# A change to a kernel

A Trainium2 kernel in Tile. Each change is traced through the code before it is run; then its result is given, and at the end why.

## The inputs

From the reference program:

~~~python
D_MODEL = 1024
BATCH = 1
SEQ = 512
DEPTH = 1
HEAD_DIM = 64
V_DIM = 2 * HEAD_DIM
N_HEADS = D_MODEL // V_DIM
D_QK = 2 * N_HEADS * HEAD_DIM
D_V = N_HEADS * V_DIM
D_CONV = D_MODEL
CONV_WIDTH = 31
D_FF = 4 * D_MODEL
N_BRANCH = 2
N_MOD = 6
ROPE_THETA = 10000.0
Q_BLOCK = 128
EPS = 1e-6
D_IN = 2 * D_CONV + 2 * D_QK + D_V + N_BRANCH * D_MODEL
kernel_name = "hybrid_conformer_diffattn_block"
_first_inputs = setup_inputs
_narrow_inputs = setup_inputs
~~~

The reference program's inputs, by name, type and shape:

~~~text
x: float32 [1, 512, 1024]
c: float32 [1, 1024]
w_ada: float32 [1, 1024, 6144]
b_ada: float32 [1, 6144]
pre_norm1: float32 [1, 1024]
post_norm1: float32 [1, 1024]
w_in: float32 [1, 1024, 7168]
conv_w: float32 [1, 31, 1024]
conv_b: float32 [1, 1024]
conv_ln_g: float32 [1, 1024]
conv_ln_b: float32 [1, 1024]
conv_w_out: float32 [1, 1024, 1024]
conv_b_out: float32 [1, 1024]
lambda_q1: float32 [1, 64]
lambda_k1: float32 [1, 64]
lambda_q2: float32 [1, 64]
lambda_k2: float32 [1, 64]
head_norm: float32 [1, 128]
w_o: float32 [1, 1024, 1024]
pre_norm2: float32 [1, 1024]
post_norm2: float32 [1, 1024]
w_ff1: float32 [1, 1024, 4096]
w_ff2: float32 [1, 4096, 1024]
~~~

## The kernel

This version passes the check below.

~~~python
from contextlib import ExitStack
import numpy as np
import concourse.bass as bass
import concourse.tile as tile
from concourse import mybir
from concourse.masks import make_causal_mask, make_identity
from concourse._compat import with_exitstack
F32 = mybir.dt.float32
F32R = mybir.dt.float32r
BF16 = mybir.dt.bfloat16
AF = mybir.ActivationFunctionType
ALU = mybir.AluOpType
AX = mybir.AxisListType
P = 128
D = 1024
T = 512
KT = D // P
NTB = T // P
NH = 8
HD = 64
CW = 31
PAD = CW - 1
UW = 544
DFF = 4 * D
EPS = 1e-6
LAM_INIT = 0.2
NEG = -1e30
CFG = {'raw': 3, 'hi': 3, 'lo': 3, 'ahead': 1, 'araw': 1, 'qk': 10, 'vb': 3, 'plane': 5, 'dma_u': 3, 'dma_g': 1, 'dma_r': 3, 'dma_c': 0, 'dma_o': 0, 'dma_f1': 0, 'dma_f2': 0, 'dma_first': 1, 'r_u': 0.7, 'r_g': 0.45, 'r_p': 0.45, 'r_c': 0.4, 'd1': 2.6, 'd2': 1.0, 'd3': 1.0, 'evac': 200, 'mod_pe': ((0, 0), (0, 1)), 'wa': 6, 'f_dve': 1, 'wn': 1, 'tail': 2, 'co_att': 7, 'nsplit': 2, 'lag': 8, 'rope_dma': 1, 'ada_dma': 0, 'r_a': 0.15, 'rb': 1, 'tail0': 0, 'sc_dve': 1, 'deep': 1, 'alb': 2, 'h2_act': 0, 'fpre': 2, 'mod_wait': 1, 'pin_mod': 0, 'pin_aT': 0, 'pin_oT': 0, 'ada_rl': 0, 'av_copy': 1, 'nfore': 2, 'kfore': 4, 'wo_at': 5}
def r32(ap):
    return ap.bitcast(F32R)
def halves(n=2):
    return [slice(i * T, (i + 1) * T) for i in range(n)]
@with_exitstack
def block_kernel(ctx, tc, io, out):
    nc = tc.nc
    w_in, w_ada = io["w_in"][0], io["w_ada"][0]
    w_co, w_o, w_ff1, w_ff2 = io["conv_w_out"][0], io["w_o"][0], io["w_ff1"][0], io["w_ff2"][0]
    x_src = io["x"][0].rearrange("(b p) d -> b p d", p=P)
    out_v = out[0].rearrange("(b p) d -> b p d", p=P)
    const = ctx.enter_context(tc.tile_pool(name="const", bufs=1))
    planes = ctx.enter_context(tc.tile_pool(name="planes", bufs=1))
    wp = ctx.enter_context(tc.tile_pool(name="wp", bufs=1))
    tmp = ctx.enter_context(tc.tile_pool(name="tmp", bufs=1))
    ps = ctx.enter_context(tc.tile_pool(name="ps", bufs=1, space=bass.MemoryType.PSUM))
    def plane(name):
        return tmp.tile([P, T], F32, tag="plane", name=name, bufs=CFG["plane"])
    def small(name, n):
        return tmp.tile([P, n], F32, tag="small", name=name, bufs=16)
    def ps_proj(name):
        return ps.tile([P, T], F32, tag="pj", name=name, bufs=2)
    def ps_wide(name):
        return ps.tile([P, 2, T], F32, tag="s", name=name, bufs=2)
    def ps_t(name):
        return ps.tile([P, T], F32, tag="t", name=name)
    def ps_o(name):
        return ps.tile([P, T], F32, tag="o", name=name)
    p0_stack = ExitStack()
    p0 = p0_stack.enter_context(tc.tile_pool(name="p0", bufs=1))
    pa = p0.tile([P, P], F32, name="pa")
    pb = p0.tile([P, P], F32, name="pb")
    pc = p0.tile([8, P], F32, name="pc")
    nc.sync.dma_start(pc, io["c"].rearrange("o (r c) -> (o r) c", c=P))
    nc.scalar.dma_start(pa[0:48], io["b_ada"].rearrange("o (r c) -> (o r) c", c=P))
    nc.scalar.dma_start(pa[48:56], io["pre_norm1"].rearrange("o (r c) -> (o r) c", c=P))
    x_sb = p0.tile([P, NTB, D], F32, name="x_sb")
    ident = const.tile([P, P], F32, name="ident")
    make_identity(nc, ident)
    cs = const.tile([P, KT], F32, name="cs")
    pt = ps_t("c_t")
    nc.tensor.transpose(pt[:, 0:8], pc, ident[0:8, 0:8])
    silu = nc.scalar.activation(cs, pt[:, 0:8], AF.Silu)
    def load_wa(k0, n):
        was = []
        for base in (D, 0):
            wa = p0.tile([P, KT, CFG["wn"] * P], F32, tag="wa", name="wa", bufs=CFG["wa"])
            c0 = base + k0 * P
            nc.sync.dma_start(wa[:, :, 0:n], w_ada[:, c0:c0 + n].rearrange("(k p) c -> p k c", p=P))
            was.append(wa)
        return was
    wa_first = load_wa(0, P)
    for tb in range(NTB):
        nc.sync.dma_start(x_sb[:, tb], x_src[tb])
    one = const.tile([P, 1], F32, name="one")
    nc.vector.memset(one, 1.0)
    onesd = const.tile([P, P], F32, name="onesd")
    nc.vector.memset(onesd, 1.0 / D)
    mhalf = const.tile([P, 4], F32, name="mhalf")
    nc.vector.memset(mhalf, -0.5)
    epsc = const.tile([P, 1], F32, name="epsc")
    nc.vector.memset(epsc, EPS)
    identr = const.tile([P, P], F32, name="identr")
    maskr = const.tile([P, P], F32, name="maskr")
    pac = const.tile([P, 56], F32, name="pac")
    pbc = const.tile([P, 57], F32, name="pbc")
    bada1 = const.tile([P, 48], F32, name="bada1")
    cw = const.tile([P, KT, CW], F32, name="cw")
    s1, sh1, s2, sh2, g1, g2 = (const.tile([P, KT], F32, name=n) for n in ("s1", "sh1", "s2", "sh2", "g1", "g2"))
    hnc = const.tile([P, 1], F32, name="hnc")
    neglam = const.tile([P, 1], F32, name="neglam")
    bada = pac[:, 0:48]
    pre1 = pac[:, 48:56]
    conv_b, ln_g, ln_b, b_out, pre2, post1, post2 = (pbc[:, 8 * i:8 * i + 8] for i in range(7))
    def group(slot, name, width=T):
        w = UW if slot == "U" else T
        pairs = [None] * (KT // 2)
        def at(ct, sl=slice(0, width)):
            i = ct // 2
            if pairs[i] is None:
                pairs[i] = planes.tile([P, 2, w], F32, tag=f"{slot}{i}", name=f"{name}{i}")
            return pairs[i][:, ct % 2, sl]
        def pair(i):
            at(2 * i)
            return pairs[i]
        at.pair = pair
        return at
    U, ACC, GC, GA = group("U", "u", PAD + T), group("ACC", "acc"), group("GC", "gc"), group("GA", "ga")
    HH, HL = group("HH", "hh"), group("HL", "hl")
    def rstd_of(dst, ms):
        nc.gpsimd.tensor_scalar(ms[:, 0:1], ms[:, 0:1], ms[:, 1:2] if ms.shape[1] == 2 else 0.0, EPS, ALU.add, ALU.add)
        nc.gpsimd.tensor_tensor(dst, ms[:, 0:1], mhalf[:, 0:1], ALU.pow)
    nsplit = {}
    def sub_w(hi, lo, raw, kind):
        nc.scalar.copy(r32(hi), raw)
        n = nsplit[kind] = nsplit.get(kind, 0) + 1
        every = CFG.get("dma_" + kind, 0)
        if kind == "first" and n <= CFG["f_dve"]:
            every = 0
        if every == 1 or (every > 1 and n % every):
            nc.scalar.activation(r32(lo), raw, AF.Copy, scale=-1.0)
            nc.gpsimd.dma_start(r32(lo), raw, accum_op=ALU.add)
        else:
            vec.tensor_tensor(r32(lo), raw, hi, ALU.subtract)
    def raw_tile(shape, name):
        return wp.tile(shape, F32, tag="raw", name=f"raw_{name}", bufs=CFG["raw"])
    def split_w(raw, shape, name, kind):
        hi = wp.tile(shape, F32, tag="hi", name=f"hi_{name}", bufs=CFG["hi"])
        lo = wp.tile(shape, F32, tag="lo", name=f"lo_{name}", bufs=CFG["lo"])
        sub_w(hi, lo, raw, kind)
        return hi, lo
    def w_cols(w, col, name, kind):
        raw = raw_tile([P, KT, P], name)
        nc.sync.dma_start(raw, w[:, col:col + P].rearrange("(k p) c -> p k c", p=P))
        return split_w(raw, [P, KT, P], name, kind)
    def w_v(g, kk):
        raw = raw_tile([P, 4, 2 * P], "v")
        c0 = 4 * D + 2 * g * P
        nc.sync.dma_start(raw, w_in[kk * T:(kk + 1) * T, c0:c0 + 2 * P].rearrange("(k p) c -> p k c", p=P))
        return split_w(raw, [P, 4, 2 * P], "v", "r")
    def w_rows(w, k, name, kind):
        raw = raw_tile([P, D], name)
        nc.sync.dma_start(raw, w[k * P:(k + 1) * P])
        return split_w(raw, [P, D], name, kind)
    w_specs, w_ready = [], []
    def next_w():
        while w_specs and len(w_ready) <= CFG["ahead"]:
            fn, *args = w_specs.pop(0)
            w_ready.append(fn(*args))
        return w_ready.pop(0)
    plog = []
    def mm3(o, sh, sl, mh, ml, first, last):
        nc.tensor.matmul(o, r32(sh), r32(mh), start=first, stop=False)
        nc.tensor.matmul(o, r32(sh), r32(ml), start=False, stop=False)
        plog[:] = [nc.tensor.matmul(o, r32(sl), r32(mh), start=False, stop=last)]
    vlog = []
    class Front:
        def __getattr__(self, name):
            op = getattr(nc.vector, name)
            def call(*args, **kw):
                ins = op(*args, **kw)
                vlog.append(ins.ins if hasattr(ins, "ins") else ins)
                return ins
            return call
    class Beside:
        def __getattr__(self, name):
            op = getattr(nc.vector, name)
            def call(*args, **kw):
                lag = CFG["lag"]
                if lag < 0 or len(vlog) <= lag:
                    return op(*args, **kw)
                with tc.issue_after(vlog[-1 - lag]):
                    return op(*args, **kw)
            return call
    vec, bgv = Front(), Beside()
    def ins_of(ins):
        return ins.ins if hasattr(ins, "ins") else ins
    def behind(on=True):
        return tc.issue_after(ins_of(plog[-1])) if on and plog else ExitStack()
    clk = dict(t=0.0, bg=0.0, ada=0.0, rate=0.0, resume=0.0)
    att_q, bg_q, ada_q = [], [], []
    def tick(dt):
        clk["t"] += dt
        clk["bg"] += dt * clk["rate"]
        while bg_q and clk["bg"] >= 1.0:
            clk["bg"] -= 1.0
            if next(bg_q[0], "end") == "end":
                bg_q.pop(0)
        clk["ada"] += dt * CFG["r_a"]
        while ada_q and clk["ada"] >= 1.0:
            clk["ada"] -= 1.0
            if next(ada_q[0], "end") == "end":
                ada_q.pop(0)
        while att_q and clk["t"] >= clk["resume"]:
            d = next(att_q[0], None)
            if d is None:
                att_q.pop(0)
            else:
                clk["resume"] = clk["t"] + d
    def drain_att():
        while att_q:
            if next(att_q[0], None) is None:
                att_q.pop(0)
    def drain_bg(left=0):
        while ada_q and not left:
            if next(ada_q[0], "end") == "end":
                ada_q.pop(0)
        while len(bg_q) > left:
            if next(bg_q[0], "end") == "end":
                bg_q.pop(0)
    def proj(mh, ml, o):
        hi, lo = next_w()
        for k in range(KT):
            mm3(o, hi[:, k], lo[:, k], mh(k), ml(k), k == 0, k == KT - 1)
            tick(0.65)
    nfirst = 3
    for ct in range(nfirst, KT):
        w_specs += [(w_cols, w_in, ct * P, "ua", "u"), (w_cols, w_in, D + ct * P, "ub", "u")]
    for g in range(NH // 2):
        for c0 in (2 * D, 3 * D, 2 * D + T, 3 * D + T):
            w_specs.append((w_cols, w_in, c0 + g * P, "qk", "r"))
        w_specs += [(w_v, g, 0), (w_v, g, 1)]
        w_specs += [(w_cols, w_in, 6 * D + ct * P, "gate", "g") for ct in (2 * g, 2 * g + 1)]
    conv_gates = (4, 5, 6, 7, 0, 1, 2, 3)
    for ct in conv_gates:
        w_specs.append((w_cols, w_in, 5 * D + ct * P, "gate", "g"))
    for ct in range(KT):
        w_specs.append((w_cols, w_co, ct * P, "co", "c"))
    cwr = p0.tile([CW, D], F32, name="cwr")
    lamv = p0.tile([P, 4, HD], F32, name="lamv")
    pt = ps_t("pa_t")
    nc.tensor.transpose(pt[:, 0:56], pa[0:56], ident[0:56, 0:56])
    nc.vector.tensor_copy(pac, pt[:, 0:56])
    nc.vector.tensor_scalar(bada1, bada, 1.0, None, ALU.add)
    ssx = small("ssx", NTB)
    rsx = small("rsx", NTB)
    for tb in range(NTB):
        junk = p0.tile([P, D], BF16, tag="junk", name="junk")
        with tc.issue_after(silu.ins if hasattr(silu, "ins") else silu):
            nc.scalar.activation(junk, x_sb[:, tb], AF.Square, scale=D ** -0.5, accum_out=ssx[:, tb:tb + 1])
        rstd_of(rsx[:, tb:tb + 1], ssx[:, tb:tb + 1])
        nc.vector.tensor_scalar(x_sb[:, tb], x_sb[:, tb], rsx[:, tb:tb + 1], None, ALU.mult)
    grp_s = [ps_wide("g0"), ps_wide("g1")]
    grp = [ps_proj("g2"), ps_proj("g3"), grp_s[0][:, 0], grp_s[0][:, 1], grp_s[1][:, 0], grp_s[1][:, 1]]
    def first_chunk(k):
        raw = raw_tile([P, 2, nfirst * P], "f")
        rows = w_in[k * P:(k + 1) * P]
        nc.sync.dma_start(raw[:, 0], rows[:, 0:nfirst * P])
        nc.sync.dma_start(raw[:, 1], rows[:, D:D + nfirst * P])
        return split_w(raw, [P, 2, nfirst * P], "f", "first")
    for k0, nk in (((0, 1), (1, 1), (2, 2), (4, 2), (6, 2)) if CFG["wn"] == 2 else [(k, 1) for k in range(KT)]):
        n = nk * P
        was = load_wa(k0, n) if k0 else wa_first
        firsts = [first_chunk(k0 + j) for j in range(nk)]
        on_pe = [(k0, i) in CFG["mod_pe"] for i in range(2)]
        accs = [None if on_pe[i] else p0.tile([P, CFG["wn"] * P], F32, tag="acc", name="acc", bufs=4) for i in range(2)]
        for q in range(KT):
            for wa, acc in zip(was, accs):
                if acc is None:
                    continue
                if q == 0:
                    nc.vector.tensor_scalar(acc[:, 0:n], wa[:, 0, 0:n], cs[:, 0:1], None, ALU.mult)
                else:
                    nc.vector.scalar_tensor_tensor(acc[:, 0:n], wa[:, q, 0:n], cs[:, q:q + 1], acc[:, 0:n], ALU.mult, ALU.add)
        for j in range(nk):
            k = k0 + j
            po = ps_o("mod")
            js = slice(j * P, (j + 1) * P)
            for i in range(2):
                if on_pe[i]:
                    for q in range(KT):
                        nc.tensor.matmul(po[:, i:i + 1], was[i][:, q, js], cs[:, q:q + 1], start=q == 0, stop=q == KT - 1)
                else:
                    nc.tensor.matmul(po[:, i:i + 1], accs[i][:, js], one, start=True, stop=True)
            nc.vector.scalar_tensor_tensor(s1[:, k:k + 1], po[:, 0:1], bada1[:, 8 + k:9 + k], pre1[:, k:k + 1], ALU.add, ALU.mult)
            nc.vector.tensor_scalar(sh1[:, k:k + 1], po[:, 1:2], bada[:, k:k + 1], None, ALU.add)
            pt = ps_t("xT")
            for tb in range(NTB):
                nc.tensor.transpose(pt[:, tb * P:(tb + 1) * P], x_sb[:, tb, k * P:(k + 1) * P], ident)
            h = plane("h")
            nc.scalar.activation(r32(HH(k)), pt, AF.Identity, bias=sh1[:, k:k + 1], scale=s1[:, k:k + 1])
            nc.scalar.activation(h, pt, AF.Identity, bias=sh1[:, k:k + 1], scale=s1[:, k:k + 1])
            nc.vector.tensor_tensor(r32(HL(k)), h, HH(k), ALU.subtract)
            hi, lo = firsts[j]
            for i in range(2 * nfirst):
                sl = (slice(None), i % 2, slice((i // 2) * P, (i // 2 + 1) * P))
                mm3(grp[i], hi[sl], lo[sl], HH(k), HL(k), k == 0, k == KT - 1)
    for i, n in enumerate(("conv_b", "conv_ln_g", "conv_ln_b", "conv_b_out", "pre_norm2", "post_norm1", "post_norm2")):
        nc.sync.dma_start(pb[8 * i:8 * i + 8], io[n].rearrange("o (r c) -> (o r) c", c=P))
    nc.sync.dma_start(pb[56:57], io["head_norm"])
    nc.sync.dma_start(cwr, io["conv_w"][0])
    for i, n in enumerate(("lambda_q1", "lambda_q2", "lambda_k1", "lambda_k2")):
        nc.sync.dma_start(lamv[:, i], io[n][0].partition_broadcast(P))
    maskf = p0.tile([P, P], F32, name="maskf")
    make_causal_mask(nc, maskf, NEG)
    nc.vector.tensor_copy(r32(maskr), maskf)
    nc.vector.tensor_copy(r32(identr), ident)
    pt = ps_t("pb_t")
    nc.tensor.transpose(pt[:, 0:57], pb[0:57], ident[0:57, 0:57])
    nc.vector.tensor_copy(pbc, pt[:, 0:57])
    nc.vector.tensor_scalar(hnc, pbc[:, 56:57], (1.0 - LAM_INIT) * float(P) ** 0.5, None, ALU.mult)
    po = ps_o("cw_t")
    for ct in range(KT):
        nc.tensor.transpose(po[:, ct * CW:(ct + 1) * CW], cwr[:, ct * P:(ct + 1) * P], ident[0:CW, 0:CW])
    nc.vector.tensor_copy(cw, po[:, 0:KT * CW].rearrange("p (k c) -> p k c", c=CW))
    for i in range(KT // 2):
        nc.gpsimd.memset(U.pair(i)[:, :, 0:PAD], 0.0)
    lprod = p0.tile([P, 2, HD], F32, name="lprod")
    lsum = small("lsum", 2)
    nc.vector.tensor_tensor(lprod, lamv[:, 0:2], lamv[:, 2:4], ALU.mult)
    nc.vector.tensor_reduce(lsum, lprod, AX.X, ALU.add)
    lexp = small("lexp", 2)
    nc.scalar.activation(lexp, lsum, AF.Exp)
    nc.vector.tensor_tensor(neglam, lexp[:, 1:2], lexp[:, 0:1], ALU.subtract)
    nc.vector.tensor_scalar(neglam, neglam, -LAM_INIT, None, ALU.add)
    p0_stack.close()
    att_stack = ExitStack()
    ap_ = att_stack.enter_context(tc.tile_pool(name="att", bufs=1))
    cosT = ap_.tile([P, T], F32, name="cosT")
    sinT = ap_.tile([P, T], F32, name="sinT")
    nc.sync.dma_start(cosT, io["cos"])
    nc.sync.dma_start(sinT, io["sin"])
    u_done = [False] * KT
    def conv_steps():
        for c0 in range(0, KT, 2):
            for j in range(CW):
                for ct in (c0, c0 + 1):
                    while not u_done[ct]:
                        yield
                    src = U(ct, slice(j, j + T))
                    wcol = cw[:, ct, j:j + 1]
                    if j == 0:
                        nc.scalar.activation(ACC(ct), src, AF.Identity, bias=conv_b[:, ct:ct + 1], scale=wcol)
                    else:
                        bgv.scalar_tensor_tensor(ACC(ct), src, wcol, ACC(ct), ALU.mult, ALU.add)
                yield
    CH, CL = group("U", "ch"), group("ACC", "cl")
    def conv_norm():
        tot = plane("tot")
        bgv.tensor_tensor(tot, ACC(0), ACC(1), ALU.add)
        for ct in range(2, KT):
            bgv.tensor_tensor(tot, tot, ACC(ct), ALU.add)
            if ct % 2:
                yield
        mean = ap_.tile([P, T], F32, tag="rl", name="mean")
        pm = ps_t("mean")
        nc.tensor.matmul(pm, onesd, tot, start=True, stop=True)
        nc.scalar.copy(mean, pm)
        yield
        sqs = plane("sqs")
        for ct in range(KT):
            bgv.tensor_tensor(ACC(ct), ACC(ct), mean, ALU.subtract)
            if ct == 0:
                nc.scalar.activation(sqs, ACC(ct), AF.Square)
            else:
                sq = plane("sq")
                nc.scalar.activation(sq, ACC(ct), AF.Square)
                bgv.tensor_tensor(sqs, sqs, sq, ALU.add)
            yield
        pv = ps_t("var")
        nc.tensor.matmul(pv, onesd, sqs, start=True, stop=True)
        rl = ap_.tile([P, T], F32, tag="rl", name="rl")
        nc.scalar.activation(rl, pv, AF.Sqrt, bias=epsc)
        for i in range(4):
            bgv.reciprocal(rl[:, i * P:(i + 1) * P], rl[:, i * P:(i + 1) * P])
        yield
        for c0 in range(0, KT, 2):
            zs = [plane("z"), plane("z")]
            for ct, z in zip((c0, c0 + 1), zs):
                bgv.tensor_tensor(z, ACC(ct), rl, ALU.mult)
                nc.scalar.activation(z, z, AF.Silu, bias=ln_b[:, ct:ct + 1], scale=ln_g[:, ct:ct + 1])
            for ct, z in zip((c0, c0 + 1), zs):
                nc.scalar.copy(r32(CH(ct)), z)
                bgv.tensor_tensor(r32(CL(ct)), z, CH(ct), ALU.subtract)
            yield
    def ada_cols(base, half, dst):
        col = base * D + half * T
        if CFG["ada_dma"]:
            acc = wp.tile([P, T], F32, tag="ada", name="ada")
            for q in range(KT):
                raw = acc if q == 0 else wp.tile([P, T], F32, tag="araw", name="raw_a", bufs=CFG["araw"])
                nc.sync.dma_start(raw, w_ada[q * P:(q + 1) * P, col:col + T])
                nc.scalar.activation(raw, raw, AF.Copy, scale=cs[:, q:q + 1])
                if q:
                    nc.gpsimd.dma_start(acc, raw, accum_op=ALU.add)
                yield
        else:
            acc = plane("ada") if base == 5 or not CFG["ada_rl"] else ap_.tile([P, T], F32, tag="rl", name="ada")
            for q in range(0, KT, 2):
                raw = wp.tile([P, 2, T], F32, tag="araw", name="raw_a", bufs=CFG["araw"])
                nc.sync.dma_start(raw, w_ada[q * P:(q + 2) * P, col:col + T].rearrange("(k p) c -> p k c", p=P))
                for i in range(2):
                    if q + i == 0:
                        bgv.tensor_scalar(acc, raw[:, 0], cs[:, 0:1], None, ALU.mult)
                    else:
                        bgv.scalar_tensor_tensor(acc, raw[:, i], cs[:, q + i:q + i + 1], acc, ALU.mult, ALU.add)
                yield
        for _ in range(CFG["mod_wait"]):
            yield
        with behind(CFG["pin_mod"]):
            po = ps_t("modc")
            for i in range(4):
                nc.tensor.transpose(po[:, i * P:(i + 1) * P], acc[:, i * P:(i + 1) * P], ident)
        sl = slice(half * 4, half * 4 + 4)
        b = bada[:, base * 8 + half * 4:base * 8 + half * 4 + 4]
        bgv.tensor_reduce(dst[:, sl], po.rearrange("p (k c) -> p k c", c=P), AX.X, ALU.add)
        bgv.tensor_tensor(dst[:, sl], dst[:, sl], b, ALU.add)
    def modulations():
        for base, dst in ((4, s2), (3, sh2), (2, g1)):
            for half in range(2):
                yield from ada_cols(base, half, dst)
        bgv.scalar_tensor_tensor(s2, s2, 1.0, pre2, ALU.add, ALU.mult)
        bgv.tensor_tensor(g1, g1, post1, ALU.mult)
    def gate_mod():
        for half in range(2):
            yield from ada_cols(5, half, g2)
        bgv.tensor_tensor(g2, g2, post2, ALU.mult)
    def gate_rows(cols, slot):
        rows = post.tile([P, 2, T], F32, tag=slot, name=f"rows_{slot}")
        for half in range(2):
            dg = plane("diag")
            for i in range(4):
                ct = half * 4 + i
                vec.tensor_scalar(dg[:, i * P:(i + 1) * P], ident, cols[:, ct:ct + 1], float(D), ALU.mult, ALU.mult)
            po = ps_t("rows")
            nc.tensor.matmul(po, onesd, dg, start=True, stop=True)
            nc.scalar.copy(rows[:, half], po)
        return rows
    bg_q += [conv_steps(), conv_norm()]
    (ada_q if CFG["ada_dma"] else bg_q).append(modulations())
    def glu(ct, pa_, pb_):
        sg = plane("sg")
        with tc.high_priority(offset=CFG["evac"]):
            nc.scalar.activation(sg, pb_, AF.Sigmoid)
            vec.tensor_tensor(U(ct, slice(PAD, PAD + T)), pa_, sg, ALU.mult)
        u_done[ct] = True
    for ct in range(nfirst):
        glu(ct, grp[2 * ct], grp[2 * ct + 1])
    clk["rate"] = CFG["r_u"]
    for ct in range(nfirst, KT):
        o = ps_wide("uab")
        proj(HH, HL, o[:, 0])
        proj(HH, HL, o[:, 1])
        glu(ct, o[:, 0], o[:, 1])
    def gate(dst, ct):
        o = ps_proj("gate")
        proj(HH, HL, o)
        with tc.high_priority(offset=CFG["evac"]):
            nc.scalar.activation(dst(ct), o, AF.Sigmoid)
    def rope_a(is_q, name):
        o = ps_proj(name)
        proj(HH, HL, o)
        f, sw = plane("qf"), plane("qs")
        with tc.high_priority(offset=CFG["evac"]):
            evac = nc.scalar.activation(f, o, AF.Copy, scale=HD ** -0.5 if is_q else 1.0)
        vec.tensor_tensor(sw, f, sinT, ALU.mult)
        vec.tensor_tensor(f, f, cosT, ALU.mult)
        for b in range(4):
            s = (b ^ 1) * 32
            nc.gpsimd.dma_start(f[b * 32:(b + 1) * 32], sw[s:s + 32], accum_op=ALU.add)
        return is_q, name, f, evac
    def rope_b(g, part, after):
        is_q, name, f, _ = part
        def qk(n):
            return ap_.tile([P, T], F32, tag="qk", name=f"{name}_{n}", bufs=CFG["qk"])
        A, B = slice(0, HD), slice(HD, P)
        hi, lo = plane(f"{name}hi"), plane(f"{name}lo")
        with tc.issue_after(after) if CFG["rb"] else ExitStack():
            nc.scalar.copy(r32(hi), f)
        vec.tensor_tensor(r32(lo), f, hi, ALU.subtract)
        t0, t1 = qk("t0"), qk("t1")
        if is_q:
            for t, half in ((t0, A), (t1, B)):
                nc.sync.dma_start(t[A], hi[half])
                nc.sync.dma_start(t[B], lo[half])
            return t0, t1
        i = 2 * (1 - g % 2) + int(name[1]) - 1
        kl = planes.tile([P, 2, T], F32, tag=f"GC{i}", name=f"kl{i}")
        for j, (t, half) in enumerate(((t0, A), (t1, B))):
            for rows in (A, B):
                nc.sync.dma_start(t[rows], hi[half])
                nc.sync.dma_start(kl[rows, j], lo[half])
        return t0, t1, kl
    def v_tiles(g, between):
        hl = [next_w(), next_w()]
        vts = [ap_.tile([P, NTB, 2 * P], F32, tag="v", name="vt", bufs=CFG["vb"]) for j in range(2)]
        for b0 in (0, 2):
            o = ps_proj("v")
            for i in range(2):
                sl = slice((b0 + i) * P, (b0 + i + 1) * P)
                for k in range(KT):
                    hi, lo = hl[k // 4]
                    mm3(o[:, i * 2 * P:(i + 1) * 2 * P], HH(k, sl), HL(k, sl), hi[:, k % 4], lo[:, k % 4], k == 0, k == KT - 1)
                    tick(0.33)
            ov = o.rearrange("p (b j c) -> p b j c", j=2, c=P)
            for j in range(2):
                vh, vl = vts[j][:, b0:b0 + 2, 0:P], vts[j][:, b0:b0 + 2, P:]
                with tc.high_priority(offset=CFG["evac"]):
                    evac = nc.scalar.copy(r32(vh), ov[:, :, j])
                    vec.tensor_tensor(r32(vl), ov[:, :, j], vh, ALU.subtract)
            if b0 == 0:
                last = between(ins_of(evac))
        return vts, last
    tails = []
    def heads(g, q, kk, vts):
        units = [(j, qb) for j in range(2) for qb in range(NTB)]
        probs, acc = {}, {}
        def scores(j, qb):
            n = (qb + 1) * P
            qs = slice(qb * P, n)
            if qb == 0:
                acc[j] = [small("l", 2 * NTB), None]
            lsm = acc[j][0]
            s = ps_wide("s")
            for b in range(2):
                qt, kt, kl = q[b][j], kk[b][j], kk[b][2]
                o = s[:, b, 0:n]
                nc.tensor.matmul(o, r32(qt[:, qs]), r32(kt[:, 0:n]), start=True, stop=False)
                nc.tensor.matmul(o, r32(qt[:, qs]), r32(kl[:, j, 0:n]), start=False, stop=False)
                nc.tensor.matmul(s[:, b, qs], r32(identr), r32(maskr), start=False, stop=True)
            nm = small("nm", 2)
            vec.tensor_reduce(nm, s[:, :, 0:n], AX.X, ALU.max, negate=True)
            p = [ap_.tile([P, T], F32, tag=f"p{b}", name=f"p{b}", bufs=2 - b) for b in range(2)]
            for b in (1, 0):
                nc.scalar.activation(p[b][:, 0:n], s[:, b, 0:n], AF.Exp, bias=nm[:, b:b + 1],
                                     accum_out=lsm[:, b * NTB + qb:b * NTB + qb + 1])
            f = small("f", 1)
            vec.reciprocal(f, lsm[:, NTB + qb:NTB + qb + 1])
            vec.scalar_tensor_tensor(f, lsm[:, qb:qb + 1], neglam, f, ALU.mult, ALU.mult)
            vec.scalar_tensor_tensor(p[0][:, 0:n], p[1][:, 0:n], f, p[0][:, 0:n], ALU.mult, ALU.add)
            probs[j, qb] = p[0]
        def turn(j, qb):
            n = (qb + 1) * P
            a = probs[j, qb]
            pt = ps_t("aT")
            with behind(CFG["pin_aT"]):
                for kb in range(qb + 1):
                    ks = slice(kb * P, (kb + 1) * P)
                    nc.tensor.transpose(pt[:, ks], a[:, ks], ident)
            ah = ap_.tile([P, T], F32, tag="ah", name="ah", bufs=2)
            al = ap_.tile([P, T], F32, tag="al", name="al", bufs=CFG["alb"])
            nc.scalar.copy(r32(ah[:, 0:n]), pt[:, 0:n])
            vec.tensor_tensor(r32(al[:, 0:n]), pt[:, 0:n], ah[:, 0:n], ALU.subtract)
            probs[j, qb] = ah, al
        def weigh(j, qb):
            if qb == 0:
                acc[j][1] = ps_o("av")
            po = acc[j][1]
            ah, al = probs.pop((j, qb))
            v = vts[j]
            o = po[:, qb % 2 * 2 * P:(qb % 2 + 1) * 2 * P]
            for kb in range(qb + 1):
                ks = slice(kb * P, (kb + 1) * P)
                nc.tensor.matmul(o, r32(ah[:, ks]), r32(v[:, kb]), start=kb == 0, stop=False)
            for kb in range(qb + 1):
                ks = slice(kb * P, (kb + 1) * P)
                nc.tensor.matmul(o[:, 0:P], r32(al[:, ks]), r32(v[:, kb, 0:P]), start=False, stop=kb == qb)
        def out_part(j, qb):
            po = acc[j][1]
            if qb == 0:
                acc[j] += [ap_.tile([P, T], F32, tag="on", name="on", bufs=2), small("ss", NTB)]
            on, ss = acc[j][2:]
            qs = slice(qb * P, (qb + 1) * P)
            h = qb % 2 * 2 * P
            if CFG["av_copy"]:
                nc.scalar.copy(on[:, qs], po[:, h + P:h + 2 * P])
                vec.tensor_tensor(on[:, qs], po[:, h:h + P], on[:, qs], ALU.add)
            else:
                vec.tensor_tensor(on[:, qs], po[:, h:h + P], po[:, h + P:h + 2 * P], ALU.add)
            junk = ap_.tile([P, P], BF16, tag="junk", name="junk3")
            nc.scalar.activation(junk, on[:, qs], AF.Square, accum_out=ss[:, qb:qb + 1])
        def norm(j):
            lsm, po, on, ss = acc[j]
            l2 = small("l2", NTB)
            vec.tensor_tensor(l2, lsm[:, 0:NTB], lsm[:, 0:NTB], ALU.mult)
            vec.scalar_tensor_tensor(l2, l2, P * EPS, ss, ALU.mult, ALU.add)
            rs = small("rs", NTB)
            nc.gpsimd.tensor_tensor(rs, l2, mhalf, ALU.pow)
            tails.append((2 * g + j, on, rs))
        def scale_out():
            h, on, rs = tails[0]
            for qb in range(NTB):
                qs = slice(qb * P, (qb + 1) * P)
                if CFG["sc_dve"]:
                    vec.tensor_scalar(on[:, qs], on[:, qs], rs[:, qb:qb + 1], None, ALU.mult)
                else:
                    nc.scalar.activation(on[:, qs], on[:, qs], AF.Copy, scale=rs[:, qb:qb + 1])
        def turn_back():
            h, on, rs = tails.pop(0)
            pt = ps_t("oT")
            with behind(CFG["pin_oT"]):
                for qb in range(NTB):
                    qs = slice(qb * P, (qb + 1) * P)
                    nc.tensor.transpose(pt[:, qs], on[:, qs], ident)
            vec.scalar_tensor_tensor(GA(h), pt, hnc, GA(h), ALU.mult, ALU.mult)
        nu, deep = len(units), CFG["deep"]
        scores(*units[0])
        yield CFG["d2"]
        for i in range(nu + deep):
            if i + 1 < nu:
                scores(*units[i + 1])
                yield CFG["d1"]
            if i < nu:
                turn(*units[i])
                yield CFG["d2"]
            if i < deep:
                continue
            u = units[i - deep]
            weigh(*u)
            out_part(*u)
            if u[1] == NTB - 1:
                norm(u[0])
            elif tails and u[1] == min(CFG["tail0"], CFG["tail"]):
                scale_out()
            if tails and u[1] == CFG["tail"]:
                turn_back()
            yield CFG["d3"]
        if g == NH // 2 - 1:
            scale_out()
            yield CFG["d1"]
            turn_back()
    for g in range(NH // 2):
        clk["rate"] = CFG["r_p"]
        qk, part = [], None
        for is_q, name in ((True, "q1"), (False, "k1"), (True, "q2"), (False, "k2")):
            nxt = rope_a(is_q, name)
            if part:
                qk.append(rope_b(g, part, ins_of(nxt[3])))
            part = nxt
        vts, k2 = v_tiles(g, lambda after: rope_b(g, part, after))
        q1, k1, q2 = qk
        drain_att()
        att_q.append(heads(g, (q1, q2), (k1, k2), vts))
        for ct in (2 * g, 2 * g + 1):
            gate(GA, ct)
    clk["rate"] = CFG["r_g"]
    for ct in conv_gates:
        gate(GC, ct)
    left = 0 if CFG["ada_dma"] else 1
    while len(bg_q) > left:
        if next(bg_q[0], "end") == "end":
            bg_q.pop(0)
    clk["rate"] = CFG["r_c"]
    YH, YL = group("GC", "yh"), group("GA", "yl")
    post = None
    WOH, WOL = [], []
    def load_wo():
        k = len(WOH)
        pool, th, tl = (planes, f"HH{k}", f"HL{k}") if k < 4 else (post, f"a{k - 4}", f"b{k - 4}")
        WOH.append(pool.tile([P, D], F32, tag=th, name="woh"))
        WOL.append(pool.tile([P, D], F32, tag=tl, name="wol"))
        raw = raw_tile([P, D], "wo")
        nc.sync.dma_start(raw, w_o[k * P:(k + 1) * P])
        sub_w(WOH[k], WOL[k], raw, "o")
    def merge(i):
        ys = []
        for ct in (2 * i, 2 * i + 1):
            ys.append(plane("y"))
            vec.tensor_tensor(ys[-1], GC(ct), GA(ct), ALU.add)
        for ct, y in zip((2 * i, 2 * i + 1), ys):
            nc.scalar.copy(r32(YH(ct)), y)
            vec.tensor_tensor(r32(YL(ct)), y, YH(ct), ALU.subtract)
    def end_attention():
        drain_att()
        drain_bg()
        att_stack.close()
        return ctx.enter_context(tc.tile_pool(name="post", bufs=1))
    for ct in range(KT):
        if ct == CFG["co_att"]:
            post = end_attention()
        o = ps_proj("yc")
        proj(CH, CL, o)
        with tc.high_priority(offset=CFG["evac"]):
            vec.scalar_tensor_tensor(GC(ct), o, b_out[:, ct:ct + 1], GC(ct), ALU.add, ALU.mult)
        if ct % 2 and ct < KT - 1:
            merge(ct // 2)
        if CFG["wo_at"] <= ct < CFG["wo_at"] + 4:
            load_wo()
    if post is None:
        post = end_attention()
    merge(KT // 2 - 1)
    while len(WOH) < KT:
        load_wo()
    x2 = [post.tile([P, 2, T], F32, tag=f"x{tb}", name=f"x2{tb}") for tb in range(NTB)]
    def X(i):
        return x2[i // 2][:, i % 2]
    for tb in range(NTB):
        nc.sync.dma_start(x2[tb].rearrange("p h c -> p (h c)"), x_src[tb])
    G1 = gate_rows(g1, "g1r")
    for c in range(DFF // P):
        w_specs.append((w_cols, w_ff1, c * P, "ff1", "f1"))
    nkf = DFF // P
    nend = 8
    for c in range(nkf - nend):
        w_specs.append((w_rows, w_ff2, c, "ff2", "f2"))
    def residual(tb, hv, gr):
        ss = small("ss2", 2)
        ts = []
        for i in range(2):
            junk = plane("junk2")
            nc.scalar.activation(junk, hv[i], AF.Square, scale=D ** -0.5, accum_out=ss[:, i:i + 1])
            t = plane("t")
            vec.tensor_tensor(t, hv[i], gr[:, i], ALU.mult)
            ts.append(t)
        rs = small("rs2", 1)
        rstd_of(rs, ss)
        for i in range(2):
            xs = X(2 * tb + i)
            vec.scalar_tensor_tensor(xs, ts[i], rs, xs, ALU.mult, ALU.add)
    H2H, H2L = group("U", "h2h"), group("ACC", "h2l")
    def second_norm(tb):
        ss = small("ss3", 2)
        for i in range(2):
            junk = plane("junk3")
            nc.scalar.activation(junk, X(2 * tb + i), AF.Square, scale=D ** -0.5, accum_out=ss[:, i:i + 1])
        rs = small("rs3", 1)
        rstd_of(rs, ss)
        tsl = slice(tb * P, (tb + 1) * P)
        for i in range(2):
            xn = plane("xn")
            vec.tensor_scalar(xn, X(2 * tb + i), rs, None, ALU.mult)
            pt = ps_t("x2T") if i == 0 else ps_o("x2T")
            h = plane("h2")
            for q in range(4):
                qs = slice(q * P, (q + 1) * P)
                nc.tensor.transpose(pt[:, qs], xn[:, qs], ident)
            for q in range(4):
                ct = 4 * i + q
                qs = slice(q * P, (q + 1) * P)
                if i == CFG["h2_act"]:
                    nc.scalar.activation(h[:, qs], pt[:, qs], AF.Identity, bias=sh2[:, ct:ct + 1], scale=s2[:, ct:ct + 1])
                else:
                    vec.tensor_scalar(h[:, qs], pt[:, qs], s2[:, ct:ct + 1], sh2[:, ct:ct + 1], ALU.mult, ALU.add)
            for q in range(2):
                pi = 2 * i + q
                src = h[:, 2 * q * P:2 * (q + 1) * P].rearrange("p (q c) -> p q c", c=P)
                nc.scalar.copy(r32(H2H.pair(pi)[:, :, tsl]), src)
                vec.tensor_tensor(r32(H2L.pair(pi)[:, :, tsl]), src, H2H.pair(pi)[:, :, tsl], ALU.subtract)
    def y_part(o, tb, k0, k1):
        tsl = slice(tb * P, (tb + 1) * P)
        for half, hs in enumerate(halves()):
            for k in range(k0, k1):
                mm3(o[:, half], YH(k, tsl), YL(k, tsl), WOH[k][:, hs], WOL[k][:, hs], k == 0, k == KT - 1)
    nfore = CFG["nfore"]
    os_ = [ps_wide("y") for _ in range(nfore)]
    for tb in range(nfore):
        y_part(os_[tb], tb, 0, CFG["kfore"])
    for tb in range(NTB):
        if tb < nfore:
            o = os_[tb]
            y_part(o, tb, CFG["kfore"], KT)
        else:
            o = ps_wide("y")
            y_part(o, tb, 0, KT)
        residual(tb, (o[:, 0], o[:, 1]), G1)
        second_norm(tb)
    F0, F1 = group("HH", "f0"), group("HL", "f1")
    F2 = [None] * KT
    def fplane(c):
        if c < 16:
            return F0(c) if c < 8 else F1(c - 8)
        i = (c - 16) // 2
        if F2[i] is None:
            F2[i] = post.tile([P, 2, T], F32, tag=f"{'ab'[i // 4]}{i % 4}", name="f2")
        return F2[i][:, c % 2]
    def f_split(c, fh, fl):
        nc.scalar.copy(r32(fh), fplane(c))
        vec.tensor_tensor(r32(fl), fplane(c), fh, ALU.subtract)
    f_ready = []
    def f_next(c):
        fh, fl = plane("fh"), plane("fl")
        f_split(c, fh, fl)
        f_ready.append((fh, fl))
        return f_ready
    (ada_q if CFG["ada_dma"] else bg_q).append(gate_mod())
    clk["rate"] = 0.2
    for c in range(DFF // P):
        o = ps_proj("ff1")
        hi, lo = next_w()
        spans = ((0, 3 * P), (3 * P, T)) if c < CFG["nsplit"] else ((0, T),)
        for a, b in spans:
            for k in range(KT):
                mm3(o[:, a:b], hi[:, k], lo[:, k], H2H(k, slice(a, b)), H2L(k, slice(a, b)), k == 0, k == KT - 1)
                if c > 3:
                    tick(0.65)
        r = plane("r")
        nc.scalar.activation(r, o, AF.Relu)
        nc.scalar.activation(fplane(c), r, AF.Square)
        if c == DFF // P - 3:
            drain_bg()
            G2 = gate_rows(g2, "g1r")
            for c0 in range(CFG["fpre"]):
                f_next(c0)
    sa, sb = ps_wide("f0"), ps_wide("f1")
    fo = [(sa[:, 0], sa[:, 1]), (sb[:, 0], sb[:, 1]), (ps_t("f4"), ps_o("f5")), (ps_proj("f6"), ps_proj("f7"))]
    for c in range(nkf - nend):
        hi, lo = next_w()
        fh, fl = f_ready.pop(0) if f_ready else f_next(c).pop(0)
        for tb in range(NTB):
            tsl = slice(tb * P, (tb + 1) * P)
            for half, hs in enumerate(halves()):
                mm3(fo[tb][half], fh[:, tsl], fl[:, tsl], hi[:, hs], lo[:, hs], c == 0, False)
    LA, LB = group("ACC", "la"), group("U", "lb")
    FH, FL = group("HH", "fh"), group("HL", "fl")
    W2H = [planes.tile([P, D], F32, tag=f"{'GC' if i < 4 else 'GA'}{i % 4}", name="w2h") for i in range(nend)]
    def lo_plane(i, half):
        q = 2 * (i % 4) + half
        return LA(q) if i < 4 else LB(q)
    for i in range(nend):
        c = nkf - nend + i
        raw = raw_tile([P, D], "w2")
        nc.sync.dma_start(raw, w_ff2[c * P:(c + 1) * P])
        nc.scalar.copy(r32(W2H[i]), raw)
        for half, hs in enumerate(halves()):
            vec.tensor_tensor(r32(lo_plane(i, half)), raw[:, hs], W2H[i][:, hs], ALU.subtract)
        f_split(c, FH(i), FL(i))
    for tb in range(NTB):
        tsl = slice(tb * P, (tb + 1) * P)
        for half, hs in enumerate(halves()):
            for i in range(nend):
                mm3(fo[tb][half], FH(i, tsl), FL(i, tsl), W2H[i][:, hs], lo_plane(i, half), False, i == nend - 1)
        residual(tb, fo[tb], G2)
        for half, hs in enumerate(halves()):
            nc.sync.dma_start(out_v[tb][:, hs], X(2 * tb + half))
_INS = ["x", "c", "w_ada", "b_ada", "pre_norm1", "post_norm1", "w_in", "conv_w", "conv_b", "conv_ln_g",
        "conv_ln_b", "conv_w_out", "conv_b_out", "lambda_q1", "lambda_k1", "lambda_q2", "lambda_k2",
        "head_norm", "w_o", "pre_norm2", "post_norm2", "w_ff1", "w_ff2"]
def rope_tables():
    half = HD // 2
    inv = np.float32(10000.0) ** (-np.arange(0, HD, 2, dtype=np.float32) / np.float32(HD))
    ang = inv[:, None] * np.arange(T, dtype=np.float32)[None, :]
    cos, sin = np.cos(ang), np.sin(ang)
    return np.concatenate([cos] * 4), np.concatenate([sin, -sin] * 2)
def build(arrays):
    import concourse.bacc as _bacc
    nc = _bacc.Bacc("TRN2", target_bir_lowering=False, num_devices=1)
    io = {}
    for n, a in arrays.items():
        io[n.removeprefix("in_").removesuffix("_dram")] = nc.dram_tensor(
            n, a.shape, mybir.dt.from_np(a.dtype), kind="ExternalInput").ap()
    out = nc.dram_tensor("out_0_dram", (1, T, D), F32, kind="ExternalOutput").ap()
    with tile.TileContext(nc) as tc:
        block_kernel(tc, io, out)
    return nc
def kernel(**inputs):
    from concourse.bass_utils import run_bass_kernel_spmd as _run
    arrays = {f"in_{n}_dram": np.ascontiguousarray(np.asarray(inputs[n])) for n in _INS}
    arrays["in_cos_dram"], arrays["in_sin_dram"] = rope_tables()
    nc = build(arrays)
    r = _run(nc, [arrays], core_ids=[0])
    return r.results[0]["out_0_dram"]
~~~

## The check

Each version is built for the chip and then run in the instruction-level simulator with its race detector on. The run must end, and the outputs must be finite and agree with the reference within bounds. A version can fail by a data race, a semaphore race, a deadlock, NaN or inf, wrong values, a read of memory that it has not written, or a refusal by the build. The simulator fills memory that was never written with NaN and refuses most reads of bytes that still belong to an earlier tile. Tile gives a tile its slot at its first write; tiles of one tag take their slots in the order in which the code first writes them, while other ready work may be reordered; a deadlock over slots is found when the kernel is built. The race detector takes semaphore waits and drains, with what follows from them, as order. Queue order serves between TensorE's matmuls and transposes, except in the row-tile case below; on another engine it does not order a compute instruction's write after an earlier compute instruction's read, whatever the distance. It also counts as data races, when nothing orders them, two engines on one PSUM bank and 32-partition quadrant, reads included; two matmuls from different row tiles of one tiling mode into one bank and quadrant; and two Pool instructions in which different Q7 cores both read or both write the same 16 partitions, the cores being counted from each operand's start partition. A wait on an engine's compute instruction covers its earlier compute instructions. Most reads of SBUF or PSUM bytes last written under another tensor's name are refused, padding included.

## Change 1, to the kernel above

~~~diff
--- before.py
+++ after.py
@@ -25,7 +25,7 @@
 EPS = 1e-6
 LAM_INIT = 0.2
 NEG = -1e30
-CFG = {'raw': 3, 'hi': 3, 'lo': 3, 'ahead': 1, 'araw': 1, 'qk': 10, 'vb': 3, 'plane': 5, 'dma_u': 3, 'dma_g': 1, 'dma_r': 3, 'dma_c': 0, 'dma_o': 0, 'dma_f1': 0, 'dma_f2': 0, 'dma_first': 1, 'r_u': 0.7, 'r_g': 0.45, 'r_p': 0.45, 'r_c': 0.4, 'd1': 2.6, 'd2': 1.0, 'd3': 1.0, 'evac': 200, 'mod_pe': ((0, 0), (0, 1)), 'wa': 6, 'f_dve': 1, 'wn': 1, 'tail': 2, 'co_att': 7, 'nsplit': 2, 'lag': 8, 'rope_dma': 1, 'ada_dma': 0, 'r_a': 0.15, 'rb': 1, 'tail0': 0, 'sc_dve': 1, 'deep': 1, 'alb': 2, 'h2_act': 0, 'fpre': 2, 'mod_wait': 1, 'pin_mod': 0, 'pin_aT': 0, 'pin_oT': 0, 'ada_rl': 0, 'av_copy': 1, 'nfore': 2, 'kfore': 4, 'wo_at': 5}
+CFG = {'raw': 3, 'hi': 3, 'lo': 3, 'ahead': 1, 'araw': 1, 'qk': 10, 'vb': 3, 'plane': 5, 'dma_u': 3, 'dma_g': 1, 'dma_r': 3, 'dma_c': 0, 'dma_o': 0, 'dma_f1': 0, 'dma_f2': 0, 'dma_first': 1, 'r_u': 0.7, 'r_g': 0.52, 'r_p': 0.52, 'r_c': 0.4, 'd1': 2.6, 'd2': 1.0, 'd3': 1.0, 'evac': 200, 'mod_pe': ((0, 0), (0, 1)), 'wa': 6, 'f_dve': 1, 'wn': 1, 'tail': 2, 'co_att': 7, 'nsplit': 2, 'lag': 8, 'rope_dma': 1, 'ada_dma': 0, 'r_a': 0.15, 'rb': 1, 'tail0': 0, 'sc_dve': 1, 'deep': 1, 'alb': 2, 'h2_act': 0, 'fpre': 2, 'mod_wait': 1, 'pin_mod': 0, 'pin_aT': 0, 'pin_oT': 0, 'ada_rl': 0, 'av_copy': 1, 'nfore': 2, 'kfore': 4, 'wo_at': 5}
 def r32(ap):
     return ap.bitcast(F32R)
 def halves(n=2):
@@ -435,7 +435,7 @@
             nc.scalar.copy(rows[:, half], po)
         return rows
     bg_q += [conv_steps(), conv_norm()]
-    (ada_q if CFG["ada_dma"] else bg_q).append(modulations())
+    ada_q.append(modulations())
     def glu(ct, pa_, pb_):
         sg = plane("sg")
         with tc.high_priority(offset=CFG["evac"]):
@@ -479,14 +479,17 @@
         t0, t1 = qk("t0"), qk("t1")
         if is_q:
             for t, half in ((t0, A), (t1, B)):
-                nc.sync.dma_start(t[A], hi[half])
+                nc.scalar.dma_start(t[A], hi[half])
+            for t, half in ((t0, A), (t1, B)):
                 nc.sync.dma_start(t[B], lo[half])
             return t0, t1
         i = 2 * (1 - g % 2) + int(name[1]) - 1
         kl = planes.tile([P, 2, T], F32, tag=f"GC{i}", name=f"kl{i}")
-        for j, (t, half) in enumerate(((t0, A), (t1, B))):
+        for t, half in ((t0, A), (t1, B)):
             for rows in (A, B):
-                nc.sync.dma_start(t[rows], hi[half])
+                nc.scalar.dma_start(t[rows], hi[half])
+        for j, half in enumerate((A, B)):
+            for rows in (A, B):
                 nc.sync.dma_start(kl[rows, j], lo[half])
         return t0, t1, kl
     def v_tiles(g, between):
@@ -532,9 +535,9 @@
             for b in (1, 0):
                 nc.scalar.activation(p[b][:, 0:n], s[:, b, 0:n], AF.Exp, bias=nm[:, b:b + 1],
                                      accum_out=lsm[:, b * NTB + qb:b * NTB + qb + 1])
-            f = small("f", 1)
-            vec.reciprocal(f, lsm[:, NTB + qb:NTB + qb + 1])
-            vec.scalar_tensor_tensor(f, lsm[:, qb:qb + 1], neglam, f, ALU.mult, ALU.mult)
+            f, r1 = small("f", 1), small("r1", 1)
+            nc.gpsimd.tensor_scalar(r1, lsm[:, NTB + qb:NTB + qb + 1], -1.0, neglam, ALU.pow, ALU.mult)
+            vec.tensor_tensor(f, lsm[:, qb:qb + 1], r1, ALU.mult)
             vec.scalar_tensor_tensor(p[0][:, 0:n], p[1][:, 0:n], f, p[0][:, 0:n], ALU.mult, ALU.add)
             probs[j, qb] = p[0]
         def turn(j, qb):
@@ -568,15 +571,15 @@
             if qb == 0:
                 acc[j] += [ap_.tile([P, T], F32, tag="on", name="on", bufs=2), small("ss", NTB)]
             on, ss = acc[j][2:]
-            qs = slice(qb * P, (qb + 1) * P)
-            h = qb % 2 * 2 * P
-            if CFG["av_copy"]:
-                nc.scalar.copy(on[:, qs], po[:, h + P:h + 2 * P])
-                vec.tensor_tensor(on[:, qs], po[:, h:h + P], on[:, qs], ALU.add)
-            else:
-                vec.tensor_tensor(on[:, qs], po[:, h:h + P], po[:, h + P:h + 2 * P], ALU.add)
-            junk = ap_.tile([P, P], BF16, tag="junk", name="junk3")
-            nc.scalar.activation(junk, on[:, qs], AF.Square, accum_out=ss[:, qb:qb + 1])
+            if qb % 2 == 0:
+                return
+            o2 = on[:, (qb - 1) * P:(qb + 1) * P].rearrange("p (b c) -> p b c", c=P)
+            p2 = po.rearrange("p (b h c) -> p b h c", b=2, c=P)
+            nc.scalar.copy(o2, p2[:, :, 1])
+            vec.tensor_tensor(o2, p2[:, :, 0], o2, ALU.add)
+            for b in (qb - 1, qb):
+                junk = ap_.tile([P, P], BF16, tag="junk", name="junk3")
+                nc.scalar.activation(junk, on[:, b * P:(b + 1) * P], AF.Square, accum_out=ss[:, b:b + 1])
         def norm(j):
             lsm, po, on, ss = acc[j]
             l2 = small("l2", NTB)
@@ -587,12 +590,8 @@
             tails.append((2 * g + j, on, rs))
         def scale_out():
             h, on, rs = tails[0]
-            for qb in range(NTB):
-                qs = slice(qb * P, (qb + 1) * P)
-                if CFG["sc_dve"]:
-                    vec.tensor_scalar(on[:, qs], on[:, qs], rs[:, qb:qb + 1], None, ALU.mult)
-                else:
-                    nc.scalar.activation(on[:, qs], on[:, qs], AF.Copy, scale=rs[:, qb:qb + 1])
+            v = on.rearrange("p (b c) -> p b c", c=P)
+            vec.tensor_tensor(v, v, rs.unsqueeze(2).broadcast_to([P, NTB, P]), ALU.mult)
         def turn_back():
             h, on, rs = tails.pop(0)
             pt = ps_t("oT")
@@ -644,10 +643,7 @@
     clk["rate"] = CFG["r_g"]
     for ct in conv_gates:
         gate(GC, ct)
-    left = 0 if CFG["ada_dma"] else 1
-    while len(bg_q) > left:
-        if next(bg_q[0], "end") == "end":
-            bg_q.pop(0)
+    drain_bg()
     clk["rate"] = CFG["r_c"]
     YH, YL = group("GC", "yh"), group("GA", "yl")
     post = None
~~~

### Trace

1. The hunks in order.
- `CFG`: `r_g` and `r_p` go from 0.45 to 0.52, so the `bg_q` generators advance faster.
- `modulations()` moves from `bg_q` to `ada_q` (0.15 steps per unit of `tick`). It now runs beside the conv generators and holds a "plane" tile, an "araw" tile and briefly the "t" bank.
- `rope_b`: the `hi` copies go to the scalar DMA queue and the `lo` copies stay on sync. "qk" and "GC" tags.
- `scores`: one Pool `tensor_scalar` writes a new "small" tile `r1`, and `f` becomes one multiply.
- `out_part`: returns on even `qb`; on odd `qb` it reads both halves of `po` ("o" bank) as [128, 2, 128].
- `scale_out`: one multiply with `rs` broadcast to [128, 4, 128].
- `drain_bg()` replaces the partial drain.

2. Does `modulations()` in parallel overfill "plane" (5 slots)? `rope_b` holds the most. At its `lo` write the live tiles are the `f` of `part`, the `f` of `nxt`, `hi` and `lo`, four in all; `sw` has seen its last reader, the accumulating DMAs. `ada_cols` holds `acc` across its yields: 4 + 1 = 5, which fits exactly. A sixth would come from `conv_norm`, which keeps `tot` over 3 yields and `sqs` over 8. So the question is whether `conv_norm` overlaps a `rope_b`.

3. The clocks by hand. The U phase has 5 × 2 projections of 8 × 0.65 = 5.2, so 52 units at 0.7 give 36.4 steps. A group has 4 × 5.2 + 32 × 0.33 + 2 × 5.2 = 41.76 units; four groups give 167.04, at 0.52 that is 86.9 steps, sum 123.3. `conv_steps` has 4 × 31 = 124 yields and an end at step 125. No wait on `u_done` adds any: steps 32 on need `ct` 3, finished at 10.4 units, while step 32 comes near 45.7. Channels 4 to 7 are finished long before they are needed. Thus `conv_norm` starts at step 126, in the `conv_gates` phase, after the last `rope_b`. There `gate` takes no plane, and `conv_norm` peaks at two.

4. The other clock: `modulations()` has 6 × 5 = 30 yields and an end, 31 / 0.15 = 206.7 units, against 219 at the end of the groups. Its `acc` is therefore gone before `tot` is written. A middle trip, `rope_b` for q1 in group 1: f, f, hi, lo, acc, five tiles. The sixth tile never coincides.

5. Do `ada_cols` and the attention steps fight over the single "t" bank? `po = ps_t("modc")` is transposed into and read by `bgv.tensor_reduce` inside one `next`, and `turn` writes and reads `pt` inside one `next` too. No yield stands between write and last read, so slot order stays consistent. The columns `pre2` and `post1` come from `pbc`, written before `p0_stack.close()`.

6. After `conv_norm` ends near step 143, `bg_q` is empty and `clk["bg"]` keeps growing through the `r_c` phase, by 41.6 × 0.4 = 16.6. The first tick of the ff1 loop then runs all of `gate_mod()` at once. Each of its two halves has one plane and finishes its "t" bank at once, and ff1 adds only `r`. `drain_bg()` before `G2` finds nothing left. This shifts time, not data.

7. `rope_b` DMAs. `nc.scalar.dma_start` is a hardware-descriptor queue; the Trainium skill says plain copies may be issued from SP or ACT. Every half is still written: q gets `t[A]` from `hi` and `t[B]` from `lo`; k gets both rows of `t` from `hi` and of `kl[rows, j]` from `lo[half]`, with j still pairing A with 0 and B with 1. Separate queues carry no order between them, but the destinations are disjoint and the readers wait on both through tracked dependencies. First writes stay `t0`, then `t1`. A "qk" wait now sits on ACT, and what frees the slot is score matmuls earlier in the code, which need only earlier ACT work: no cycle.

8. `r1`: (l1 ** -1) × `neglam`, then f = l0 × r1, the same product as before. All operands are SBUF, so Pool may touch them, and all start at partition 0, so each core keeps its own 16 partitions. Pool `pow` is already used in `rstd_of`. First writes run nm, l, r1, f.

9. Does the extra "small" tile per unit break 16 slots? Between the first write of `l` and its last read in `norm` come 2 + 9 + 1 + 4 + 3 = 19 others. A strict ring would then block. But `sqs` outlives seven `sq` tiles in a 5-slot tag in the unchanged `conv_norm`, which a ring could not run; slots come from a free pool. Live at once are about l, l', ss, rs, l2 and a few nm, r1, f, below 16.

10. `out_part`. At qb 0, `weigh` fills `po[:, 0:256]`; at qb 1 it fills 256:512 with `start`, whose clear covers the whole bank. Is the unread half lost? The Trainium skill's PSUM page says the clear touches bits, not data, and no later matmul adds to the first half. So qb 1 reads both: `p2[:, :, 1]` is columns 128:256 and 384:512, `p2[:, :, 0]` the other two, matching `h + P` and `h`. The add has one PSUM input. At qb 2 `start=True` overwrites 0:256 after those reads, a tracked write-after-read. At qb 3 columns 2 and 3 of `ss` follow, then `norm` reads a complete `ss`.

11. "on" has 2 slots. The new `on` is first written at qb 1 while the older one lives until `turn_back` at qb 2: two alive, and the one before was popped by then. `scale_out` at qb 0 touches `tails[0]`, fully written.

12. `scale_out` shapes: `v` is [128, 4, 128], and `rs.unsqueeze(2)` is [128, 4, 1] with a zero step, a legal free-dimension read. Block b gets `rs[:, b]`, as the loop did. The definitions of `unsqueeze` and `broadcast_to` are not printed; nothing printed contradicts them.

13. `drain_bg()` empties both queues before `proj(CH, CL)`, so CH, CL, s2, sh2 and g1 are all complete.

14. Weighing: no fault found. The riskiest access is the fifth plane in `rope_b` beside `acc`; the 124 yields of `conv_steps` at 0.52 keep `conv_norm` out of that phase. What is left is the broadcast operand and the exact fit of planes. The forecast is a pass.

Verdict before the run: it passes the check (chance of passing: 83 in 100).

### Result

The version was refused by the build.

~~~text
AssertionError: tensor_scalar on nc.gpsimd: op0=pow and op1=mult must each be one of bypass, add, subtract, mult, max, min, is_equal, is_gt, is_ge, is_le, is_lt, the Pool engine's TENSOR_SCALAR op set (neuron-cc: NCC_IXCG966 "Instruction engine check failed (Pool)"; a bit-vector op pair is a Vector-engine-only form there, NCC_IBIR766). not_equal and the bit-vector ops run on nc.vector.tensor_scalar; divide, pow, mod and abs_max on neither engine's tensor_scalar
  line 223, in proj: tick(0.65)
  line 203, in tick: d = next(att_q[0], None)
  line 604, in heads: scores(*units[0])
  line 539, in scores: nc.gpsimd.tensor_scalar(r1, lsm[:, NTB + qb:NTB + qb + 1], -1.0, neglam, ALU.pow, ALU.mult)
~~~

## Trying a fix

The message refuses `nc.gpsimd.tensor_scalar` with op0=pow and op1=mult. Its Pool list holds mult but lacks pow, and it says pow runs on neither engine's `tensor_scalar`. The line is the new `r1` in `scores`, reached from `scores(*units[0])`, so the first attention unit stops the build. Step 8 took `rstd_of` as precedent, but there `tensor_scalar` only adds and the pow sits in `nc.gpsimd.tensor_tensor` against `mhalf`; `norm` does the same. A repair must supply l1 ** -1 and then the product with `neglam`, still on Pool, leaving `f` one Vector multiply. The accepted form is `tensor_tensor` with a column of -1.0. Putting that column beside the four -0.5 ones makes the tile 20 bytes per partition. No other printed `tensor_scalar` uses pow.

~~~diff
--- before.py
+++ after.py
@@ -85,6 +85,8 @@
     onesd = const.tile([P, P], F32, name="onesd")
     nc.vector.memset(onesd, 1.0 / D)
-    mhalf = const.tile([P, 4], F32, name="mhalf")
+    mexp = const.tile([P, 5], F32, name="mexp")
+    mhalf, mone = mexp[:, 0:4], mexp[:, 4:5]
     nc.vector.memset(mhalf, -0.5)
+    nc.vector.memset(mone, -1.0)
     epsc = const.tile([P, 1], F32, name="epsc")
     nc.vector.memset(epsc, EPS)
@@ -537,5 +539,6 @@
                                      accum_out=lsm[:, b * NTB + qb:b * NTB + qb + 1])
             f, r1 = small("f", 1), small("r1", 1)
-            nc.gpsimd.tensor_scalar(r1, lsm[:, NTB + qb:NTB + qb + 1], -1.0, neglam, ALU.pow, ALU.mult)
+            nc.gpsimd.tensor_tensor(r1, lsm[:, NTB + qb:NTB + qb + 1], mone, ALU.pow)
+            nc.gpsimd.tensor_tensor(r1, r1, neglam, ALU.mult)
             vec.tensor_tensor(f, lsm[:, qb:qb + 1], r1, ALU.mult)
             vec.scalar_tensor_tensor(p[0][:, 0:n], p[1][:, 0:n], f, p[0][:, 0:n], ALU.mult, ALU.add)
~~~

The pow now has the form that `rstd_of` and `norm` already build with, and the product stays l0 / l1 times `neglam`. Both Pool instructions start at partition 0, so each core keeps its own partitions, and Tile orders the in-place step. No tag gains a tile; the constant stays within one 32-byte pad. The build stopped before `scale_out` with its broadcast, the paired `out_part` and the exact plane count were reached, so a hidden fault there is the main risk. Chance of passing: 77 in 100.

The patched version passed the check.

The run confirms that both Pool `tensor_tensor` instructions build and that the rest of the change passes with them; nothing ran on a chip. The patch cures the fault for the check: the refused form is gone and `f` is still l0 × `neglam` / l1. It gives up doing the power and the product in one Pool instruction, spending two per unit. Staying on Pool kept the aim of the change and was not a need, although the text before the patch says "must": the starting kernel's two Vector instructions for `f` also build. No other printed place needs mending. The two hunks were run only together.

## Why change 1 failed

The message itself states the rule: on `nc.gpsimd`, each of the two operations of a `tensor_scalar` must belong to that instruction's own set. What another instruction of the engine accepts does not count. The assertion is raised as the instruction is built, so no slot, order or data value plays a part.

The starting kernel was protected because it formed `f` on the Vector engine, with `vec.reciprocal` and one `vec.scalar_tensor_tensor`.

On a chip. The build refuses this version, so no program exists and nothing reaches a chip.

The trace in hindsight. Step 8 went wrong. It closed the new instruction with "Pool `pow` is already used in `rstd_of`", which is true of another instruction only. It assumed that an operation accepted by one Pool instruction is accepted by another, and checked only memory, start partition, the product and the order of first writes.

The printed code held a hint: `rstd_of` splits the add and the power over two instructions, and `mhalf` exists only to supply -0.5 as a tensor, also for `rs` in `norm`. No call in the starting kernel puts `pow` in a `tensor_scalar`. That points at the limit; the message states it.

Step 14 named the planes and the broadcast as the remaining risks and so ranked past this line. The counts in steps 3, 4, 6 and 9 hold when redone, and the patched version keeps those changes.

To carry over. When a change puts an operation into a `tensor_scalar` on `nc.gpsimd`, check both operations against that instruction's own set; the same operation in a `tensor_tensor` on the same engine is no evidence. The other engine need not be a way out: the message puts `pow`, `divide`, `mod` and `abs_max` on neither engine's `tensor_scalar`. A constant tile such as `mhalf`, kept to feed `pow`, is a cue to look.
